# A change to a kernel

A Trainium2 kernel in raw Bass. Each change is traced through the code before it is run; then its result is given, and at the end why.

## The inputs

From the reference program:

~~~python
D_MODEL = 1024
BATCH = 1
SEQ = 256
DEPTH = 2
GRID_W = 64
CTX_LEN = 256
HEAD_DIM = 64
ATTN_SCALE = HEAD_DIM ** -0.5
BLOCK = 128
N_MIX_HEADS = D_MODEL // HEAD_DIM
A_HEADS = N_MIX_HEADS // 2
A_KV_HEADS = A_HEADS // 4
A_WINDOW = 128
B_HEADS = N_MIX_HEADS - A_HEADS
NA_KH_MAX = 8
NA_KW = 16
NA_QCOLS = 16
NA_KCOLS = 32
C_HEADS = D_MODEL // (2 * HEAD_DIM)
C_VDIM = 2 * HEAD_DIM
ROPE_THETA = 10000.0
ROPE_AXIS_DIM = HEAD_DIM // 2
FF_DIM = 256 * math.ceil(8 * D_MODEL / (3 * 256))
N_EXPERTS = 8
TOP_K = 2
EXPERT_FF = 7 * D_MODEL // 2
LN_EPS = 1e-5
N_EVEN = (DEPTH + 1) // 2
N_ODD = DEPTH // 2
DN_ALPHA = (2 * DEPTH) ** 0.25
DN_BETA = (8 * DEPTH) ** -0.25
MASK_VALUE = -1e30
A_Q = A_HEADS * HEAD_DIM
A_KV = A_KV_HEADS * HEAD_DIM
B_W = B_HEADS * HEAD_DIM
AB_SPLITS = [A_Q, A_Q + A_KV, A_Q + 2 * A_KV, A_Q + 2 * A_KV + B_W, A_Q + 2 * A_KV + 2 * B_W]
AB_IN = A_Q + 2 * A_KV + 3 * B_W
AB_OUT = A_Q + B_W
C_QK = C_HEADS * 2 * HEAD_DIM
~~~

The reference program's inputs, by name, type and shape:

~~~text
x: float32 [1, 256, 1024]
c: float32 [1, 1024]
ctx: float32 [1, 256, 1024]
c_ctx: float32 [1024]
w_mod: float32 [2, 1024, 6144]
b_mod: float32 [2, 6144]
ln_g: float32 [2, 2, 1024]
ln_b: float32 [2, 2, 1024]
w_in_ab: float32 [1, 1024, 2304]
w_out_ab: float32 [1, 1024, 1024]
sink_a: float32 [1, 8]
rpb_b: float32 [1, 8, 15, 31]
w_in_c: float32 [1, 1024, 3072]
w_out_c: float32 [1, 1024, 1024]
lam_c: float32 [1, 4, 64]
subln_c: float32 [1, 128]
w_ffn_up: float32 [1, 1024, 5632]
w_ffn_down: float32 [1, 2816, 1024]
w_router: float32 [1, 1024, 8]
w_exp_up: float32 [1, 8, 1024, 7168]
w_exp_down: float32 [1, 8, 3584, 1024]
~~~

## The kernel

This version passes the check below. Parts that the changes do not touch are left out, as marked.

~~~python
import math
from contextlib import ExitStack
import numpy as np
import concourse.bass as bass
from concourse import mybir
F32 = mybir.dt.float32
F32R = mybir.dt.float32r
U32 = mybir.dt.uint32
I32 = mybir.dt.int32
ALU = mybir.AluOpType
ACT = mybir.ActivationFunctionType
AX = mybir.AxisListType
P = 128
D = 1024
KT = D // P
SEQ = 256
CTX = 256
BLK = 4
TOK = BLK * P
DEPTH = 2
# ... lines 21 to 31 left out
FT = FF // P
DU = 1 + (FT - 2) // 4
# ... lines 34 to 37 left out
ALPHA = (2 * DEPTH) ** 0.25
SCALE = HD ** -0.5
# ... lines 40 to 56 stand in the diff
PARTS = SEQ // LANE
NC = NE * PARTS
# ... lines 59 to 63 left out
def shape_constants():
    cn = np.zeros((P, C_ALL), np.float32)
# ... lines 66 to 83 left out
    half = HD // 2
    inv = np.float32(10000.0) ** (-np.arange(0, half, 2, dtype=np.float32) / np.float32(half))
    ar = (t // GRID_W).astype(np.float32)[:, None] * inv
    ac = (t % GRID_W).astype(np.float32)[:, None] * inv
    ang = np.concatenate([ar, ar, ac, ac], -1).astype(np.float32)
# ... lines 89 to 96 stand in the diff
    cm = np.zeros((P, CM_ALL), np.float32)
    cm[:, M_TRI:M_TRI + P] = np.triu(np.ones((P, P), np.float32), 1)
    cm[:, M_IOTA:M_IOTA + BIG] = np.arange(BIG, dtype=np.float32)
    cm[:, M_I32:M_I32 + P] = np.arange(P) % LANE
    cm[:, M_ONE:M_ONE + P] = 1.0
    cm[:, M_SUM:M_SUM + LANE] = np.tile(np.eye(LANE, dtype=np.float32), (P // LANE, 1))
# ... lines 103 to 116 left out
def trunk(nc, x, ctx_in, vecs, consts, item_consts, w_mod, ln_g, ln_b, w_in_ab, w_out_ab, sink_a, rpb, w_in_c,
          w_out_c, lam_c, subln, w_up, w_down, w_router, w_eup, w_edown, out):
    ctx = ExitStack()
    with ctx:
# ... lines 121 to 125 left out
        K = 1024
# ... lines 127 to 129 left out
        ROWS_AT = sb("ROWS_AT", [P, KT, TOK], F32, 32 * K)
# ... lines 131 to 133 left out
        CN = sb("CN", [P, C_ALL], F32, 112 * K)
# ... lines 135 to 137 left out
        VT = sb("VT", [P, 160], F32, o); o += 640
        ST = sb("ST", [P, KT, LANE], F32, o); o += 1024
        MODC = sb("MODC", [P, DEPTH, 48, 2], F32, o); o += 768
# ... lines 141 to 148 left out
        ROWS_PRE = sb("ROWS_PRE", [P, 2, 512], F32, R0 + 58 * K)
# ... lines 150 to 156 left out
        S = sb("S", [P, 2, 4, 512], F32, R0 + 58 * K)
# ... lines 158 to 202 left out
        BACKR = sb("BACKR", [P, 5, 2 * P], F32R, 112 * K + 512)
# ... lines 204 to 258 left out
        GW = SM[:, 224:240].rearrange("p (b e) -> p b e", b=2)
        SLOTW = lambda n: SM[:, 368 + n:369 + n]
# ... lines 261 to 270 stand in the diff
        def move_chunk(w, n0, kh):
            chunks.append(("m", w[kh * 512:(kh + 1) * 512, n0:n0 + 512].rearrange("(k p) n -> p k n", p=P)))
        wi = w_in_ab[0]
        for n0 in (0, 256, 512, 768, 1024, 1280, 1536):
            stat_chunk(wi, n0)
        move_chunk(wi, 1792, 0)
        move_chunk(wi, 1792, 1)
        C_OUT0 = len(chunks)
# ... lines 279 to 285 left out
        C_DN = len(chunks)
        units = [(nh, u, 2 if u == 0 else 4, 0 if u == 0 else 4 * u - 2) for nh in range(2) for u in range(DU)]
# ... lines 288 to 303 left out
        m_next = 0
        for part in (("mod", 0), ("mod", 1), ("mod", 2), ("weight", 0), ("mod", 3), ("weight", 1),
                     ("mod", 4), ("mod", 5), ("mod", 6), ("mod", 7)):
            loads.append(part)
# ... lines 308 to 322 stand in the diff
            return RAW[:, pos[kind, c] % RING, :]
        def landed(kind, c):
            if (kind, c) in early:
                return s_early[c], 16
            return s_landed[pos[kind, c] % RING], 16 * (pos[kind, c] // RING + 1)
        def kview(kind, t):
            k = {"s": 8, "m": 4, "h": 2}[kind]
            return t[:, 0:CW // 2 if kind == "h" else CW].rearrange("p (k n) -> p k n", k=k)
# ... lines 331 to 340 left out
        s_modused = sem("mod_chunk_used")
# ... lines 342 to 348 left out
        s_modrow = sem("mod_row_copied")
        s_modcol = sem("mod_columns_in_psum")
        s_modc = sem("mod_columns_ready")
# ... lines 352 to 456 left out
        s_lam = sem("lambda_exp_input")
        s_lame = sem("lambda_exp_done")
# ... lines 459 to 465 stand in the diff
        def n_keys(l, b):
            return CTX if l == 0 and b < 2 else TOK
        def pts_before(gi):
            return 4 * gi if gi <= NG0 else 4 * NG0 + 2 * (gi - NG0)
# ... lines 470 to 596 left out
        def _(sp):
            sp.dma_start(VR[:, :], vecs[0:112, :]).then_inc(s_const, 16)
            sp.dma_start(VRN[:, :], vecs[112:160, :]).then_inc(s_const, 16)
            sp.dma_start(CN[:, :], consts).then_inc(s_const, 16)
            def load_tokens(half):
                cols = slice(half * 512, (half + 1) * 512)
                for b in range(2):
                    sp.dma_start(X[:, b, cols], ctx_in[0, b * P:(b + 1) * P, cols]).then_inc(s_x[half], 16)
# ... lines 605 to 612 stand in the diff
                    before, cb = order_of[pos[what, c] - RING]
                    sp.wait_ge(s_lo if before == "weight" else s_modused, cb + 1)
                if what == "mod":
                    load_mod(c)
                else:
                    kind, src = chunks[c]
                    sp.dma_start(kview(kind, raw(what, c)), src).then_inc(landed(what, c)[0], 16)
                if (what, c) == ("weight", 1):
                    load_tokens(1)
            sp.wait_ge(s_lo, C_MOE)
            sp.wait_ge(s_tab, 1)
            def load_experts(i, phase):
                e = {}
                for q, (who, what, st, h) in enumerate(order):
# ... lines 627 to 631 left out
                    if q >= MRING or not isinstance(i, int):
                        sp.wait_ge(*chunk_used(q - MRING, i))
# ... lines 634 to 637 left out
                    sp.dma_start(expert_raw(q), src.rearrange("e p n -> p (e n)")).then_inc(s_mland[q % MRING], 16)
# ... lines 639 to 644 left out
            sp.wait_ge(*chunk_used(2 - MRING, last_i + 1))
            sp.dma_start(LNR3[:, 0, :], ln_g[1, 1].partition_broadcast(P)).then_inc(s_lnr3, 16)
            sp.dma_start(LNR3[:, 1, :], ln_b[1, 1].partition_broadcast(P)).then_inc(s_lnr3, 16)
            for n, (b, half) in enumerate(((2, 0), (2, 1), (3, 0), (3, 1))):
                cols = slice(half * 512, (half + 1) * 512)
                sp.wait_ge(s_fin, n + 1)
                sp.dma_start(out[0, (b - 2) * P:(b - 1) * P, cols], X[:, b, cols]).then_inc(s_out, 16)
            sp.wait_ge(s_out, 64)
        @block.gpsimd
        def _(gp):
            gp.memset(ZP[:, :], 0.0).then_inc(s_zp, 1)
            gp.memset(ZERO[:, :], 0.0).then_inc(s_zero, 1)
            gp.memset(ST[:, :, 2:LANE], 0.0).then_inc(s_stz, 1)
            gp.dma_start(SINK[:, :], sink_a[0].partition_broadcast(P)).then_inc(s_small, 16)
            gp.dma_start(LAMP[:, :], lam_c[0].rearrange("a b -> (a b)").partition_broadcast(P)).then_inc(s_small, 16)
            gp.dma_start(SUBC[:, :], subln[0].rearrange("(p o) -> p o", o=1)).then_inc(s_small, 16)
            gp.wait_ge(s_zp, 1)
            for h in range(B_HEADS):
# ... lines 663 to 669 stand in the diff
            fb = fbias.rearrange("(h r) c z -> r h (c z)", h=B_HEADS)
            for r in range(ROWS):
# ... lines 672 to 677 left out
            for p in range(3):
                if p % 2 == 0:
                    gp.wait_ge(s_otr, 16 if p == 0 else 20)
                else:
                    gp.wait_ge(s_ln, ln_before[p])
                gp.dma_start(LNR[:, 0, :], ln_g[p // 2, p % 2].partition_broadcast(P)).then_inc(s_lnr, 16)
                gp.dma_start(LNR[:, 1, :], ln_b[p // 2, p % 2].partition_broadcast(P)).then_inc(s_lnr, 16)
                if p == 2:
                    gp.dma_start(CM[:, :], item_consts).then_inc(s_cm, 16)
                    gp.memset(WR[:, :, :], 0.0).then_inc(s_wz, 1)
                    gp.wait_ge(s_wz, 1)
                    gp.dma_start(WR[:, :, 0:NE], w_router[0].rearrange("(k p) e -> p k e", p=P)).then_inc(s_wr, 16)
            for b in (2, 3):
                xb = X[:, b, :]
                gp.wait_ge(s_lnr, 96)
                gp.wait_ge(s_xh, ln_before[2] + b - 1)
                gp.wait_ge(s_hps, h_before[3] + 2 * (b - 1))
                gp.tensor_tensor(xb, xb, LNR[:, 0, :], ALU.mult).then_inc(s_gpx, 1)
                gp.wait_ge(s_gpx, b - 1)
                gp.tensor_tensor(xb, xb, LNR[:, 1, :], ALU.add).then_inc(s_ln, 1)
            gp.wait_ge(s_sel, 1)
            for part in range(4):
                gp.memset(ACC[part][:, :], 0.0).then_inc(s_ini, 1)
        @block.tensor
        def _(pe):
            mm = nc.tensor.matmul
            def mm3(ps, ah, al, bh, bl, start, stop):
                mm(ps, ah, bh, start=start, stop=False)
                mm(ps, ah, bl, start=False, stop=False)
                return mm(ps, al, bh, start=False, stop=stop)
# ... lines 708 to 726 stand in the diff
                    pe.wait_ge(s_x[dt // 4], 64)
                    if dt >= 6:
# ... lines 729 to 733 left out
            def first_half(t, w, j, ks):
                for k in ks:
                    if t == 0:
                        pe.wait_ge(s_hr, k + 1)
                    cols = slice(j * P, (j + 1) * P)
                    mm3(PS[:, tile_bank(0, t), :], kview("s", WH[:, w, :])[:, k, cols], kview("s", WL[:, w, :])[:, k, cols],
                        HH[:, k, :], HL[:, k, :], k == 0, False)
# ... lines 741 to 770 stand in the diff
                pe.wait_ge(s_ln, ln_before[h])
                for dt in range(KT):
# ... lines 773 to 786 left out
            def h_halves():
                for n, b in enumerate(ln_blocks(0)):
# ... lines 789 to 794 left out
                    for dt in range(KT):
                        bank, at = half_place(1, turn, dt)
                        last = nc.tensor.transpose(PS[:, bank, at + j * P:at + (j + 1) * P],
                                                   X[:, b, dt * P:(dt + 1) * P], ident)
                        if j == 1:
                            last.then_inc(s_hps, 1)
# ... lines 801 to 808 stand in the diff
                    last = nc.tensor.transpose(PS[:, bank, at + n * P:at + (n + 1) * P],
                                               X[:, ln_blocks(1)[n], dt * P:(dt + 1) * P], ident)
                    if n == 1:
                        last.then_inc(s_hps, 1)
            def turn_context(part):
# ... lines 814 to 818 left out
                for dt in range(4 * part, 4 * part + 4):
                    bank, at = half_place(2, 1, dt)
# ... lines 821 to 824 left out
            def early_pair(ps, h, w, q, toks):
# ... lines 826 to 828 left out
                for j in range(2):
                    cols = slice(j * P, (j + 1) * P)
# ... lines 831 to 839 left out
            def gates(p):
                l, seg = p // 2, 2 if p % 2 == 0 else 5
# ... lines 842 to 929 left out
            def attention0():
# ... lines 931 to 966 left out
                scores(1, *gs[1], range(4))
# ... lines 968 to 983 stand in the diff
                        scores(i + 2, *gs[i + 2], (2, 3))
                    weigh(i, b, g, 0)
                    weigh(i, b, g, 1)
            def attention1():
# ... lines 988 to 1008 left out
                def weigh(i):
# ... lines 1010 to 1012 left out
                    pe.wait_ge(s_otr, NG0)
# ... lines 1014 to 1020 left out
                def turn_block(q):
                    pe.wait_ge(s_ob, q + 1)
                    pe.wait_ge(s_exp, 4 * (NG0 + NG1))
# ... lines 1024 to 1030 left out
                for i in range(NG1):
                    turn(i)
                    if i + 2 < NG1:
                        scores(i + 2)
# ... lines 1035 to 1048 stand in the diff
                        pe.wait_ge(s_gate, 4 if l == 0 else 10)
                    for kh in range(2):
                        w = split_ready(c)
                        for b in ln_blocks(2 * l):
                            if l == 1 and nh == 0:
                                pe.wait_ge(s_otr, NG0 + 2 * (b - 2) + kh + 1)
# ... lines 1055 to 1064 left out
            def ffn():
# ... lines 1066 to 1091 left out
                for i, (nh, u, nk, k0) in enumerate(units):
                    w = split_ready(c)
# ... lines 1094 to 1100 stand in the diff
                        for k in range(nk):
                            last = mm3(PS[:, y_bank(1, nh, b), :], down_hi(i)[:, k, tk], down_lo(i)[:, k, tk],
                                       kview(kind, WH[:, w, :])[:, k, :], kview(kind, WL[:, w, :])[:, k, :],
                                       u == 0 and k == 0, u == DU - 1 and k == nk - 1)
                        if u == DU - 1:
                            last.then_inc(s_dn, 1)
                        if (nh, u) == (1, DU - 1) and n >= 2:
                            turn_latents(n - 2)
                    if u < DU - 1:
                        last.then_inc(s_dn, 1)
# ... lines 1111 to 1136 stand in the diff
                for k in (0, 4, 1, 5, 2, 6, 3, 7):
                    if k < 4:
# ... lines 1139 to 1162 left out
                mm(PS[:, 2, 8:16], one, MASKS[:, 0, :], start=False, stop=True).then_inc(s_rk, 1)
                pe.wait_ge(s_pr, 1)
                mm(PS[0:NC, 3, 16:24], one[0:NC, 0:NC], CMPR, start=True, stop=True).then_inc(s_nd, 1)
                pe.wait_ge(s_pp, 1)
                mm(PS[0:NC, 3, 24:25], tri[0:NC, 0:NC], PRES, start=True, stop=True).then_inc(s_ix, 1)
# ... lines 1168 to 1195 left out
            def scatter_split(bank, b, n, start):
                hi = YAH[:, n, :] if n < 2 else YSH[:, n - 2, :]
                lo = YLO[:, n, :] if n < 4 else YLX[:, :]
                at = BACKR[:, n, b * P:(b + 1) * P]
# ... lines 1200 to 1214 left out
            def experts():
# ... lines 1216 to 1224 left out
                def phases(i):
                    first = isinstance(i, int)
# ... lines 1227 to 1436 left out
        def _(act):
            fn = nc.scalar.activation
            done = [0]
            def split(upto):
                for c in range(done[0], min(upto, C_MOE)):
                    act.wait_ge(*landed("weight", c))
                    if c >= 2:
                        act.wait_ge(*used[c - 2])
                    fn(WH[:, c % 2, 0:width(c)], raw("weight", c)[:, 0:width(c)], ACT.Copy).then_inc(s_hi, 1)
                    done[0] = c + 1
# ... lines 1447 to 1455 stand in the diff
                    act.wait_ge(s_hps, dt + 1)
                    fn(F[:, dt, :], PS[:, token_bank(dt), :], ACT.Copy).then_inc(s_xt, 1)
            def modulate_first(half):
                act.wait_ge(s_xt, 4 * half + 4)
                act.wait_ge(s_modc, half + 1)
                for dt in (4 * half + 2, 4 * half + 3):
                    for s, lo in ((1, 0), (0, CTX)):
                        last = fn(F[:, dt, lo:lo + 256], F[:, dt, lo:lo + 256], ACT.Identity,
# ... lines 1464 to 1481 stand in the diff
                        if h == 3 and s == 1:
                            continue
                        last = fn(F[:, dt, lo:lo + 256], PS[:, dt % 4, lo:lo + 256], ACT.Identity,
                                  bias=MODC[:, l, seg * 8 + dt, s:s + 1],
                                  scale=MODC[:, l, (seg + 1) * 8 + dt, s:s + 1])
                    last.then_inc(s_hf, 1)
            def h_router():
                act.wait_ge(s_modf, 1)
                act.wait_ge(s_hps, h_before[3] + 3)
                for dt in range(4):
                    fn(F[:, dt, CTX:TOK].rearrange("p (b q) -> p b q", b=2), PS[:, 0:2, dt * P:(dt + 1) * P],
                       ACT.Identity, bias=MODF[:, 0, dt:dt + 1], scale=MODF[:, 1, dt:dt + 1]).then_inc(s_hf, 1)
            def project(l):
                t = 0 if l == 0 else NT0
                for c, tiles in projection(l):
# ... lines 1497 to 1499 left out
                    for cols, dst in tiles:
# ... lines 1501 to 1507 left out
                        else:
                            fn(dst, PS[:, tile_bank(l, t), cols], ACT.Copy).then_inc(s_qdr, 1)
# ... lines 1510 to 1512 left out
            def attention0():
# ... lines 1514 to 1524 left out
                def block_hi(i):
                    b, g = gs[i]
                    act.wait_ge(s_ops, 2 * i + 2)
                    fn(HH[:, 2 * g:2 * g + 2, b * P:(b + 1) * P],
                       PS[:, 4 + i % 2, 0:256].rearrange("p (j q) -> p j q", j=2), ACT.Copy).then_inc(s_oth, 1)
# ... lines 1530 to 1534 left out
                for i, (b, g) in enumerate(gs):
# ... lines 1536 to 1540 left out
                    for j in range(4):
                        n = 4 * i + j
                        act.wait_ge(s_ptp, n + 1)
# ... lines 1544 to 1551 stand in the diff
                    gi = NG0 + i
                    for j in range(4):
                        act.wait_ge(s_nm, NG0 + 4 * i + j + 1)
                        fn(S[:, gi % 2, j, :], PS[:, S1_BANKS[j], :], ACT.Exp, bias=NM(gi)[:, j:j + 1],
                           scale=SCALE, accum_out=SU(gi)[:, j:j + 1]).then_inc(s_exp, 1)
                def turned(i):
                    for j in range(2):
                        n = pts_before(NG0 + i) + j
                        act.wait_ge(s_ptp, n + 1)
                        fn(PT[:, n % 2, :], PS[:, 2 + n % 2, :], ACT.Copy).then_inc(s_ptc, 1)
                def squares(i):
                    q, g = i // 4, i % 4
                    act.wait_ge(s_osb, i + 1)
                    for h in range(2):
                        at = 2 * g + h
                        fn(TQ[:, :], osb1(q)[:, at * P:(at + 1) * P], ACT.Square,
                           accum_out=SS(q)[:, at:at + 1]).then_inc(s_sqa, 1)
# ... lines 1569 to 1614 left out
            def modulate(h, turn, dts):
                l, seg = h // 2, 3 * (h % 2)
                half, toks = half_tokens(h, turn)
                for dt in dts:
                    act.wait_ge(s_hps, h_before[h] + turn * KT + min(dt // 2 * 2 + 2, KT))
                    bank, at = half_place(h, turn, dt)
                    fn(F[:, dt, toks], PS[:, bank, at:at + CTX], ACT.Identity,
                       bias=MODC[:, l, seg * 8 + dt, 1 - half:2 - half],
# ... lines 1623 to 1664 left out
            def product_hi(i):
                nh, u, nk, k0 = units[i]
                if i >= 2:
                    act.wait_ge(*used[C_DN + i - 2])
                act.wait_ge(s_mul, min(k0 + nk, FT))
                fn(down_hi(i)[:, 0:nk, :], GT[:, k0:k0 + nk, :], ACT.Copy).then_inc(s_gh, 1)
# ... lines 1671 to 1682 left out
                    for i in range(2):
                        product_hi(i)
# ... lines 1685 to 1695 stand in the diff
            root_table()
            norm_latents()
# ... lines 1698 to 1700 left out
            fn(LSUM[:, :], PS[:, 4, 0:SEQ], ACT.Copy).then_inc(s_ll, 1)
# ... lines 1702 to 1705 left out
            def gathered(i, dt):
                act.wait_ge(s_gat, i * KT + (dt + 1))
                ps = PS[:, 7 if dt % 2 == 0 else 1, 0:SLOTS]
                shift, scale = MODC[:, 1, 24 + dt, 0:1], MODC[:, 1, 32 + dt, 0:1]
                fn(FE[:, dt, :], ps[:, 0:BIG], ACT.Identity, bias=shift, scale=scale)
                fn(FS[:, dt, :], ps[:, BIG:SLOTS], ACT.Identity, bias=shift, scale=scale).then_inc(s_gev, 1)
            def gathered_hi(i, kh):
                act.wait_ge(s_gev, i * KT + 4 * (kh + 1))
                half = slice(4 * kh, 4 * kh + 4)
                fn(HE[:, half, :], FE[:, half, :], ACT.Copy).then_inc(s_heh, 1)
            def out_one(j, nh, i):
                if j == "big":
                    act.wait_ge(s_bused, i * BPI + (4 * NST + (nh + 1) * NST))
                    for s in range(2):
                        fn(YA[:, s, :], PS[:, 2 * nh + s, :], ACT.Copy).then_inc(s_y, 1)
                else:
                    act.wait_ge(*small_used(j, "d", NST - 1, nh, i))
                    fn(YS[:, j, :], PS[:, 4 + j, :], ACT.Copy).then_inc(s_y, 1)
            def out_first_half(j, i):
                act.wait_ge(s_back01, 1)
                if j == "big":
                    act.wait_ge(s_bused, i * BPI + 5 * NST)
                    for s in range(2):
                        fn(YAH[:, s, :], PS[:, s, :], ACT.Identity, bias=SM[:, 373:374], scale=SLOTW(s)).then_inc(s_y, 1)
# ... lines 1730 to 1745 left out
            for kh in range(2):
                for dt in (4 * kh, 4 * kh + 1):
                    act.wait_ge(s_gat, 4 * kh + 2)
                    fn(FE[:, dt, :], PS[:, dt // 2, dt % 2 * BIG:(dt % 2 + 1) * BIG], ACT.Identity,
                       bias=MODC[:, 1, 24 + dt, 0:1], scale=MODC[:, 1, 32 + dt, 0:1]).then_inc(s_gev, 2)
# ... lines 1751 to 1856 left out
        def _(dve):
# ... lines 1858 to 1874 left out
            v.tensor_copy(VT[:, :], PS[:, 7, 0:160]).then_inc(s_vtc, 1)
            dve.wait_ge(s_vtc, 1)
            for l in range(DEPTH):
# ... lines 1878 to 1898 stand in the diff
                    if j < 2:
                        for s, lo in ((1, 0), (0, CTX)):
                            last = v.tensor_scalar(F[:, dt, lo:lo + 256], F[:, dt, lo:lo + 256], MODC[:, 0, 8 + dt, s:s + 1],
                                                   MODC[:, 0, dt, s:s + 1], ALU.mult, ALU.add)
                        link(last)
                    else:
                        dve.wait_ge(s_hf, 4 * half + 2 * (j - 1))
                    link(v.tensor_copy(HH[:, dt, :], F[:, dt, :]))
# ... lines 1907 to 1918 stand in the diff
            dve.wait_ge(s_small, 48)
# ... lines 1920 to 1945 left out
            def spread(p, b):
# ... lines 1947 to 1950 left out
                v.tensor_tensor(xb, xb, LNR[:, 1, :], ALU.add).then_inc(s_ln, 1)
# ... lines 1952 to 1962 left out
            def attention0():
# ... lines 1964 to 1966 left out
                def front(gi, b, g):
                    nk = n_keys(0, b)
                    two = b >= 2
                    for j in range(4):
# ... lines 1971 to 1975 left out
                        if two:
                            add = CN[:, C_MA + (b - 2) * SEQ:C_MA + (b - 1) * SEQ] if g < 2 else \
# ... lines 1978 to 2024 left out
                link(v.tensor_scalar(LAM, LAM, -LAM_INIT, None, ALU.add))
                for i, (b, g) in enumerate(gs):
# ... lines 2027 to 2039 stand in the diff
                def front(i):
                    gi = NG0 + i
# ... lines 2042 to 2059 left out
                def back(i):
                    gi, g = NG0 + i, i % 4
                    dve.wait_ge(s_ops, 2 * NG0 + i + 1)
                    r = RI(gi).rearrange("p (h i) -> p h i", i=2)
                    v.tensor_tensor(osb1(i // 4)[:, g * 256:(g + 1) * 256].rearrange("p (h d) -> p h d", h=2),
                                    PS[:, 4 + i % 2, 0:256].rearrange("p (h d) -> p h d", h=2),
                                    r[:, :, 0:1].to_broadcast([P, 2, P]), ALU.mult).then_inc(s_osb, 1)
                def mean_squares(q):
                    dve.wait_ge(s_sqa, 8 * (q + 1))
                    v.tensor_scalar(SS(q), SS(q), 1.0 / P, EPS, ALU.mult, ALU.add).then_inc(s_ssq, 1)
# ... lines 2070 to 2234 left out
            product_lo(1)
            for i in range(len(units)):
# ... lines 2237 to 2252 stand in the diff
            v.memset(SM[:, 244:245], 0.0).then_inc(s_blo, BPI)
            v.memset(SM[:, 245:246], 0.0).then_inc(s_y, 10)
# ... lines 2255 to 2264 left out
            v.tensor_tensor(MASKS, OH[:, :, 0, :], OH[:, :, 1, :], ALU.add).then_inc(s_rm, 1)
            dve.wait_ge(s_rm, 1)
            parts = lambda m: m.rearrange("p b (e t) -> p b e t", t=PARTS)
            v.tensor_copy(parts(MASKP), MASKS.unsqueeze(3).to_broadcast([P, 2, NE, PARTS])).then_inc(s_rm, 1)
# ... lines 2269 to 2351 left out
            def first_half_lo(n, i):
                dve.wait_ge(s_y, i * 10 + 10 + (3, 4, 1, 2, 5)[n])
                ps = PS[:, n, :] if n < 2 else PS[:, 2 + n, :]
# ... lines 2355 to 2362 left out
            def last_sums(i):
# ... lines 2364 to 2384 left out
                for n in range(2):
# ... lines 2386 to 2389 left out
                    for h in range(2):
                        cols = slice(h * 512, (h + 1) * 512)
# ... lines 2392 to 2416 left out
            def phases(i):
                first = isinstance(i, int)
# ... lines 2419 to 2509 left out
INPUTS = ["x", "ctx", "vecs", "consts", "item_consts", "w_mod", "ln_g", "ln_b", "w_in_ab", "w_out_ab", "sink_a", "rpb_b",
          "w_in_c", "w_out_c", "lam_c", "subln_c", "w_ffn_up", "w_ffn_down", "w_router", "w_exp_up", "w_exp_down"]
# ... lines 2512 to 2517 stand in the diff
    given = {k: np.ascontiguousarray(v) for k, v in inputs.items()}
    given["vecs"] = np.concatenate([given["b_mod"].reshape(-1, P), given["c"].reshape(-1, P),
# ... lines 2520 to 2526 stand in the diff
    given["item_consts"] = item_constants()
    nc = bacc.Bacc("TRN2", target_bir_lowering=False, num_devices=1)
# ... lines 2529 to 2536 left out
~~~

## The check

Each version is built for the chip and then run in the instruction-level simulator with its race detector on. The run must end, and the outputs must be finite and agree with the reference within bounds. A version can fail by a data race, a semaphore race, a deadlock, NaN or inf, wrong values, a read of memory that it has not written, or a refusal by the build. The simulator fills memory that was never written with NaN and refuses most reads of bytes that still belong to an earlier tile.

## Change 1, to the kernel above

~~~diff
--- before.py
+++ after.py
@@ -40,17 +40,18 @@
 MASK = -1e30 / SCALE
 LAM_INIT = 0.8 - 0.6 * math.exp(-0.3)
 CW = 2048
-NB_MOD = 6 * D // 512
-N_MOD = NB_MOD * 2
-MOD_PRE, MOD_ATT, MOD_DOWN = 4, 13, (5, 2)
+MOD_UNITS = 12
+MQ = 4
+MOD_PRE, MOD_ATT, MOD_DOWN = 2, 7, 2
+MOD_LAST = MOD_PRE + MOD_ATT + MOD_DOWN
 LANE = 32
 RING = 4
 MRING = 8
 DR = 2 * ROWS - 1
 DC = 2 * NKW - 1
 ZL = 2 * GRID_W - 1
-C_ID, C_ROT, C_MA, C_MB, C_COS, C_SIN, C_IOTA, C_ADD = 0, 128, 256, 768, 832, 1088, 1344, 1352
-C_ALL = 1354
+C_ID, C_ROT, C_MA, C_MB, C_COS, C_SIN, C_IOTA = 0, 128, 256, 768, 832, 1088, 1344
+C_ALL = 1352
 NS = 3
 BIG = 2 * P
 SLOTS = BIG + NS * LANE
@@ -89,8 +90,6 @@
     ang = np.concatenate([ang, ang], -1).T
     cn[:, C_COS:C_COS + SEQ] = np.cos(ang)
     cn[:, C_SIN:C_SIN + SEQ] = np.sin(ang)
-    for j in range(0, P, LANE):
-        cn[j:j + 2, C_ADD:C_ADD + 2] = np.eye(2, dtype=np.float32)
     cn[:, C_IOTA:C_IOTA + 8] = np.arange(8, dtype=np.float32)
     return cn
 def item_constants():
@@ -261,10 +260,22 @@
         PS = ctx.enter_context(nc.psum_tensor("PS", [P, 8, 512], F32))
         fbias = nc.dram_tensor("bias_rows", [B_HEADS * DR, GRID_W, ZL], F32, kind="Internal").ap()
         ident = CN[:, C_ID:C_ID + P]
-        def mod_row(n):
-            if n < MOD_PRE:
-                return ROWS_PRE[:, n % 2, :].rearrange("p (j q) -> p j q", j=4)
-            return ROWS_AT[:, n % 2 * 4:n % 2 * 4 + 4, TOK - P:TOK]
+        def mod_row(u):
+            if u < MOD_PRE:
+                return ROWS_PRE[:, u, 0:256].rearrange("p (h q) -> p h q", h=2)
+            return ROWS_AT[:, 4 + u % 2 * 2:6 + u % 2 * 2, TOK - P:TOK]
+        def mod_place(u):
+            if u < MOD_PRE:
+                return 6 + u, 0
+            if u < MOD_PRE + MOD_ATT:
+                return 7, u % 2 * 256
+            return (0, u % 2 * 256) if u < MOD_LAST else (4, 0)
+        def column_place(u):
+            if u < MOD_PRE:
+                return 2 + u, 0
+            if u < MOD_PRE + MOD_ATT:
+                return 6, 0
+            return (2, u % 2 * 256) if u < MOD_LAST else (6, 0)
         chunks = []
         def stat_chunk(w, n0):
             chunks.append(("s", w[:, n0:n0 + 256].rearrange("(k p) n -> p k n", p=P)))
@@ -308,15 +319,13 @@
             m_next += part[0] == "mod"
         for c in range(2, C_MOE):
             loads.append(("weight", c))
-            rows_here = {C_OUT0: MOD_ATT, C_DN + DU + 2: 1, C_DN + DU + 3: 1}.get(c, int(C_DN < c <= C_DN + MOD_DOWN[0]))
-            for _ in range(2 * rows_here):
+            chunks_here = {C_OUT0: MQ * MOD_ATT, C_DN + DU + 2: 2, C_DN + DU + 3: 2}
+            for _ in range(chunks_here.get(c, 2 * (C_DN < c <= C_DN + 2 * MOD_DOWN))):
                 loads.append(("mod", m_next))
                 m_next += 1
-        assert m_next == DEPTH * N_MOD
+        assert m_next == MOD_UNITS * MQ
         early = [("weight", 0), ("weight", 1)]
         pos = {key: i for i, key in enumerate(key for key in loads if key not in early)}
-        def mod_block(n):
-            return (0, 2, 1, 3)[n] if n < MOD_PRE else n % NB_MOD
         def raw(kind, c):
             if (kind, c) in early:
                 return RAWF[:, c, :]
@@ -459,7 +468,7 @@
         s_dve = sem("vector_chain")
         groups = [[(b, g) for b in range(4) for g in range(4)], [(b, g) for b in (2, 3) for g in range(4)]]
         NG0 = len(groups[0])
-        assert MOD_ATT <= NG0 - 3 and MOD_PRE + MOD_ATT + sum(MOD_DOWN) == DEPTH * NB_MOD
+        assert 2 * MOD_ATT <= NG0 - 2 and MOD_LAST + 1 == MOD_UNITS
         g_base = [0, NG0]
         pt_base = [0, 4 * NG0]
         NPT = 4 * NG0 + 2 * len(groups[1])
@@ -605,8 +614,7 @@
                     sp.dma_start(X[:, 2 + b, cols], x[0, b * P:(b + 1) * P, cols]).then_inc(s_x[half], 16)
             load_tokens(0)
             def load_mod(m):
-                l, nb, kh = m // N_MOD, mod_block(m // 2), m % 2
-                sp.dma_start(raw("mod", m), w_mod[l, nb, kh]).then_inc(landed("mod", m)[0], 16)
+                sp.dma_start(raw("mod", m), w_mod[m // MQ, m % MQ]).then_inc(landed("mod", m)[0], 16)
             order_of = {v: k for k, v in pos.items()}
             for what, c in loads:
                 if (what, c) not in early and pos[what, c] >= RING:
@@ -663,7 +671,7 @@
                 gp.dma_start(ZP[h * DR:(h + 1) * DR, GRID_W - NKW:GRID_W - NKW + DC],
                              rpb[0, h, KH_MAX - ROWS:KH_MAX - ROWS + DR]).then_inc(s_zpl, 16)
             gp.wait_ge(s_zpl, 16 * B_HEADS)
-            gp.wait_ge(s_modused, 2 * MOD_PRE)
+            gp.wait_ge(s_modused, MQ * MOD_PRE)
             rows = ZP[:, 0:ZL]
             gp.dma_start(fbias, rows.unsqueeze(1).to_broadcast([B_HEADS * DR, GRID_W, ZL])).then_inc(s_fb, 16)
             gp.wait_ge(s_fb, 16)
@@ -708,19 +716,21 @@
             pe.wait_ge(s_const, 48)
             nc.tensor.transpose(PS[:, 7, 0:112], VR[:, :], CN[0:112, C_ID:C_ID + 112])
             nc.tensor.transpose(PS[:, 7, 112:160], VRN[:, :], CN[0:48, C_ID:C_ID + 48]).then_inc(s_vt, 1)
-            def mod_columns(n, bank):
-                pe.wait_ge(s_modrow, n + 1)
-                for j in range(4):
-                    at = (mod_block(n) * 4 + j) * 2
-                    last = mm(PS[:, bank, at:at + 2], mod_row(n)[:, j, :], CN[:, C_ADD:C_ADD + 2],
-                              start=True, stop=True)
-                return last
-            def mod_half(n, kh, bank):
-                pe.wait_ge(*landed("mod", 2 * n + kh))
-                w = kview("m", raw("mod", 2 * n + kh))
-                for k in range(4):
-                    last = mm(PS[k * LANE:(k + 1) * LANE, bank, :], ST[:, kh * 4 + k, :], w[:, k, :],
-                              start=(kh == 0), stop=(kh == 1))
+            def mod_columns(u):
+                pe.wait_ge(s_modrow, u + 1)
+                bank, at = column_place(u)
+                for h in range(2):
+                    last = nc.tensor.transpose(PS[:, bank, at + h * P:at + (h + 1) * P], mod_row(u)[:, h, :], ident)
+                last.then_inc(s_modcol, 1)
+            def mod_chunk(m):
+                u, q = divmod(m, MQ)
+                bank, at = mod_place(u)
+                pe.wait_ge(*landed("mod", m))
+                w = raw("mod", m).rearrange("p (k j n) -> p k j n", k=2, j=4)
+                for k in range(2):
+                    for j in range(4):
+                        last = mm(PS[j * LANE:(j + 1) * LANE, bank, at:at + 256], ST[:, 2 * q + k, :], w[:, k, j, :],
+                                  start=(q == 0 and k == 0), stop=(q == MQ - 1 and k == 1))
                 last.then_inc(s_modused, 1)
             def turn_tokens(dts):
                 for dt in dts:
@@ -741,30 +751,24 @@
             pe.wait_ge(s_silu, 2)
             pe.wait_ge(s_stz, 1)
             turn_tokens(range(0, 4))
-            mod_half(0, 0, 6)
-            mod_half(0, 1, 6)
-            mod_half(1, 0, 7)
-            mod_columns(0, 2)
-            mod_half(1, 1, 7)
-            mod_columns(1, 2).then_inc(s_modcol, 1)
+            for m in range(MQ):
+                mod_chunk(m)
+            mod_columns(0)
             pe.wait_ge(s_lo, 1)
             first_half(0, 0, 0, range(0, 2))
-            pe.wait_ge(s_modrow, 1)
-            mod_half(2, 0, 6)
+            mod_chunk(MQ)
             first_half(0, 0, 0, range(2, 4))
-            mod_half(2, 1, 6)
+            mod_chunk(MQ + 1)
             pe.wait_ge(s_modc, 1)
             turn_tokens(range(4, 6))
             first_half(1, 0, 1, range(0, 4))
             turn_tokens(range(6, KT))
-            pe.wait_ge(s_modrow, 2)
-            mod_half(3, 0, 7)
-            mod_half(3, 1, 7)
+            mod_chunk(MQ + 2)
+            mod_chunk(MQ + 3)
             pe.wait_ge(s_lo, 2)
             first_half(2, 1, 0, range(0, 4))
             pe.wait_ge(s_xt, KT)
-            mod_columns(2, 3)
-            mod_columns(3, 3).then_inc(s_modcol, 1)
+            mod_columns(1)
             first_half(3, 1, 1, range(0, 4))
             def h_phase(h):
                 bs = ln_blocks(h) if h == 3 else (0, 1, 2, 3)
@@ -801,8 +805,8 @@
             def turn_latents(n):
                 if n == 0:
                     pe.wait_ge(s_yread, y_read[1] + 4)
-                    pe.wait_ge(s_modrow, DEPTH * NB_MOD)
-                    pe.wait_ge(s_modc, 4 + MOD_ATT)
+                    pe.wait_ge(s_modrow, MOD_UNITS)
+                    pe.wait_ge(s_modc, MOD_UNITS)
                 pe.wait_ge(s_xh, ln_before[1] + n + 1)
                 for dt in range(KT):
                     bank, at = half_place(2, 0, dt)
@@ -968,16 +972,15 @@
                 for i, (b, g) in enumerate(gs):
                     if i + 2 < len(gs):
                         scores(i + 2, *gs[i + 2], (0, 1))
-                    if 1 <= i <= MOD_ATT:
-                        if i >= 2:
-                            pe.wait_ge(s_modc, i + 1)
-                        mod_columns(MOD_PRE + i - 1, 6).then_inc(s_modcol, 1)
-                    if i < MOD_ATT:
-                        mod_half(MOD_PRE + i, 0, 7)
+                    if i % 2 == 0 and 2 <= i <= 2 * MOD_ATT:
+                        u = MOD_PRE + i // 2 - 1
+                        pe.wait_ge(s_modc, u)
+                        mod_columns(u)
+                    if i < 2 * MOD_ATT:
+                        mod_chunk(MQ * MOD_PRE + 2 * i)
+                        mod_chunk(MQ * MOD_PRE + 2 * i + 1)
                     turn(i, b, g, 0)
                     turn(i, b, g, 1)
-                    if i < MOD_ATT:
-                        mod_half(MOD_PRE + i, 1, 7)
                     turn(i, b, g, 2)
                     turn(i, b, g, 3)
                     if i + 2 < len(gs):
@@ -1035,14 +1038,14 @@
                     weigh(i)
                 turn_block(0)
                 pe.wait_ge(s_osb, NG1)
-                pe.wait_ge(s_modc, 4 + MOD_ATT)
+                pe.wait_ge(s_modc, MOD_UNITS)
                 gates(2)
                 turn_block(1)
             def project_out(l):
                 c = C_OUT0 if l == 0 else C_OUT1
                 if l == 0:
                     pe.wait_ge(s_otr, NG0)
-                    pe.wait_ge(s_modc, 2 + MOD_ATT)
+                    pe.wait_ge(s_modc, MOD_PRE + MOD_ATT)
                     gates(0)
                 for nh in range(2):
                     if nh == 1:
@@ -1094,7 +1097,7 @@
                     pe.wait_ge(s_gl, i + 1)
                     if i == DU:
                         pe.wait_ge(s_gate, 8)
-                        pe.wait_ge(s_modc, 3 + MOD_ATT)
+                        pe.wait_ge(s_modc, MOD_LAST)
                     kind = chunks[c][0]
                     for n, b in enumerate(ln_blocks(1)):
                         tk = slice(b * P, (b + 1) * P)
@@ -1111,26 +1114,18 @@
                     if i == 0:
                         pe.wait_ge(s_mul, FT)
                         gates(1)
-                    if 1 <= i <= MOD_DOWN[0]:
-                        n = MOD_PRE + MOD_ATT + i - 1
+                    if 1 <= i <= 2 * MOD_DOWN:
                         pe.wait_ge(s_gate, 8)
-                        if i >= 3:
-                            pe.wait_ge(s_modrow, n - 1)
-                        for kh in range(2):
-                            mod_half(n, kh, i % 2)
-                        if i >= 2:
-                            mod_columns(n - 1, 2)
-                        if i == MOD_DOWN[0]:
-                            mod_columns(n, 2).then_inc(s_modcol, 1)
-                    if DU + 2 <= i < DU + 2 + MOD_DOWN[1]:
-                        n = DEPTH * NB_MOD - MOD_DOWN[1] + i - DU - 2
+                        for n in range(2):
+                            mod_chunk(MQ * (MOD_PRE + MOD_ATT) + 2 * (i - 1) + n)
+                    if i in (3, 5):
+                        mod_columns(MOD_PRE + MOD_ATT + i // 2 - 1)
+                    if i in (DU + 2, DU + 3):
                         pe.wait_ge(s_yread, y_read[1] + 3)
-                        for kh in range(2):
-                            mod_half(n, kh, 4 + n % 2)
-                    if DU + 3 <= i < DU + 3 + MOD_DOWN[1]:
-                        last = mod_columns(DEPTH * NB_MOD - MOD_DOWN[1] + i - DU - 3, 6)
-                        if i == DU + 2 + MOD_DOWN[1]:
-                            last.then_inc(s_modcol, 1)
+                        for n in range(2):
+                            mod_chunk(MQ * MOD_LAST + 2 * (i - DU - 2) + n)
+                    if i == DU + 4:
+                        mod_columns(MOD_LAST)
                     c += 1
             def router():
                 pe.wait_ge(s_wr, 16)
@@ -1447,9 +1442,10 @@
             act.wait_ge(s_vtc, 1)
             for s in range(2):
                 fn(ST[:, :, s], VT[:, 96 + 8 * s:104 + 8 * s], ACT.Silu).then_inc(s_silu, 1)
-            def mod_row_out(n, bank):
-                act.wait_ge(s_modused, 2 * n + 2)
-                fn(mod_row(n), PS[:, bank, :].rearrange("p (j q) -> p j q", j=4), ACT.Copy)\
+            def mod_row_out(u):
+                bank, at = mod_place(u)
+                act.wait_ge(s_modused, MQ * u + MQ)
+                fn(mod_row(u), PS[:, bank, at:at + 256].rearrange("p (h q) -> p h q", h=2), ACT.Copy)\
                     .then_inc(s_modrow, 1)
             def tokens_out(dts):
                 for dt in dts:
@@ -1464,18 +1460,16 @@
                                   bias=MODC[:, 0, dt, s:s + 1], scale=MODC[:, 0, 8 + dt, s:s + 1])
                     last.then_inc(s_hf, 2)
             tokens_out(range(0, 4))
-            mod_row_out(0, 6)
             split(1)
-            mod_row_out(1, 7)
+            mod_row_out(0)
             modulate_first(0)
             split(2)
-            mod_row_out(2, 6)
             tokens_out(range(4, KT))
-            mod_row_out(3, 7)
+            mod_row_out(1)
             modulate_first(1)
             def h_phase(h):
                 l, seg = h // 2, 3 * (h % 2)
-                act.wait_ge(s_modc, 4 + MOD_ATT)
+                act.wait_ge(s_modc, MOD_UNITS)
                 for dt in range(KT):
                     act.wait_ge(s_hps, h_before[h] + dt + 1)
                     for s, lo in ((1, 0), (0, CTX)):
@@ -1544,8 +1538,8 @@
                         if i >= 1 and j % 2 == 0:
                             act.wait_ge(s_ops, 2 * (i - 1) + j // 2 + 1)
                         fn(PT0[:, j, 0:nk], PS[:, 2 + n % 2, 0:nk], ACT.Copy).then_inc(s_ptc, 1)
-                    if i < MOD_ATT:
-                        mod_row_out(MOD_PRE + i, 7)
+                    if i % 2 == 1 and i < 2 * MOD_ATT:
+                        mod_row_out(MOD_PRE + i // 2)
                     block_hi(i)
             def attention1():
                 def exps(i):
@@ -1685,11 +1679,10 @@
             for i in range(len(units)):
                 if i == 0:
                     gates(1)
-                if 1 <= i <= MOD_DOWN[0]:
-                    mod_row_out(MOD_PRE + MOD_ATT + i - 1, i % 2)
-                if DU + 2 <= i < DU + 2 + MOD_DOWN[1]:
-                    n = DEPTH * NB_MOD - MOD_DOWN[1] + i - DU - 2
-                    mod_row_out(n, 4 + n % 2)
+                if i in (2, 4):
+                    mod_row_out(MOD_PRE + MOD_ATT + i // 2 - 1)
+                if i == DU + 3:
+                    mod_row_out(MOD_LAST)
                 split(min(C_DN + i + 3, C_IN1 + 1))
                 if i + 2 < len(units):
                     product_hi(i + 2)
@@ -1878,21 +1871,19 @@
                 for seg in (1, 4):
                     at = VT[:, l * 48 + seg * 8:l * 48 + seg * 8 + 8]
                     link(v.tensor_scalar(at, at, 1.0, None, ALU.add))
-            mod_batches = [0]
-            def mod_columns(n0, n1, bank):
-                mod_batches[0] += 1
-                dve.wait_ge(s_modcol, mod_batches[0])
-                l, nb = divmod(n0, NB_MOD)
-                nb, ne = nb * 4, (nb + n1 - n0) * 4
-                ps = PS[:, bank, nb * 2:ne * 2].rearrange("p (n s) -> p n s", s=2)
-                v.tensor_tensor(MODC[:, l, nb:ne, :], ps, VT[:, l * 48 + nb:l * 48 + ne].unsqueeze(2)
-                                .to_broadcast([P, ne - nb, 2]), ALU.add).then_inc(s_modc, 1)
-            def first_columns(half, bank):
-                mod_batches[0] += 1
-                dve.wait_ge(s_modcol, mod_batches[0])
-                pick = lambda t, s: t.rearrange("p (g a k s) -> p g a k s", g=2, a=2, s=s)[:, :, half, :, :]
-                v.tensor_tensor(pick(MODC[:, 0, 0:16, :].rearrange("p n s -> p (n s)"), 2), pick(PS[:, bank, 0:32], 2),
-                                pick(VT[:, 0:16], 1).to_broadcast([P, 2, 4, 2]), ALU.add).then_inc(s_modc, 1)
+            def mod_columns(u):
+                dve.wait_ge(s_modcol, u + 1)
+                bank, at = column_place(u)
+                ps = PS[:, bank, at:at + 256].rearrange("p (h j q) -> p h j q", h=2, j=4)[:, :, :, 0:2]
+                if u < MOD_PRE:
+                    cols = MODC[:, 0, 0:16, :].rearrange("p (h u j) s -> p h u j s", h=2, u=2)[:, :, u, :, :]
+                    bias = VT[:, 0:16].rearrange("p (h u j) -> p h u j", h=2, u=2)[:, :, u, :]
+                else:
+                    l, seg = divmod(u, 6)
+                    cols = MODC[:, l, seg * 8:seg * 8 + 8, :].rearrange("p (h j) s -> p h j s", h=2)
+                    at = l * 48 + seg * 8
+                    bias = VT[:, at:at + 8].rearrange("p (h j) -> p h j", h=2)
+                v.tensor_tensor(cols, ps, bias.unsqueeze(3).to_broadcast([P, 2, 4, 2]), ALU.add).then_inc(s_modc, 1)
             def first_split(half):
                 for j in range(4):
                     dt = 4 * half + j
@@ -1907,12 +1898,12 @@
                     v.tensor_tensor(HL[:, dt, :], F[:, dt, :], HH[:, dt, :].bitcast(F32),
                                     ALU.subtract).then_inc(s_hr, 1)
             split(1)
-            first_columns(0, 2)
+            mod_columns(0)
             dve.wait_ge(s_modc, 1)
             dve.wait_ge(s_xt, 4)
             first_split(0)
             split(2)
-            first_columns(1, 3)
+            mod_columns(1)
             dve.wait_ge(s_modc, 2)
             dve.wait_ge(s_xt, KT)
             first_split(1)
@@ -2027,13 +2018,12 @@
                     if i + 1 < len(gs):
                         front(i + 1, *gs[i + 1])
                     normalise(i)
-                    if 1 <= i <= MOD_ATT:
-                        n = MOD_PRE + i - 1
-                        mod_columns(n, n + 1, 6)
+                    if i % 2 == 0 and 2 <= i <= 2 * MOD_ATT:
+                        mod_columns(MOD_PRE + i // 2 - 1)
                     if i >= 1:
                         block_lo(i - 1)
                 block_lo(NG0 - 1)
-                dve.wait_ge(s_modc, 2 + MOD_ATT)
+                dve.wait_ge(s_modc, MOD_PRE + MOD_ATT)
                 fold(0, 3, 0)
                 fold(1, 0, 1).then_inc(s_fold, 1)
             def attention1():
@@ -2237,16 +2227,14 @@
                 split(min(C_DN + i + 3, C_IN1 + 1))
                 if i + 2 < len(units):
                     product_lo(i + 2)
-                if i == MOD_DOWN[0] - 1:
-                    n = MOD_PRE + MOD_ATT
-                    mod_columns(n, n + MOD_DOWN[0], 2)
+                if i in (4, 5):
+                    mod_columns(MOD_PRE + MOD_ATT + i - 4)
                 if i == DU:
                     dve.wait_ge(s_ln, 4)
                     residual(1, 0)
                 if i == DU + 3:
-                    n = DEPTH * NB_MOD
-                    mod_columns(n - MOD_DOWN[1], n, 6)
-                    dve.wait_ge(s_modc, 3 + MOD_ATT)
+                    mod_columns(MOD_LAST)
+                    dve.wait_ge(s_modc, MOD_LAST)
                     fold_router()
             norm_latents()
             mixer(1)
@@ -2512,6 +2500,11 @@
 def in_chunks(w, axes):
     w = w.transpose(axes)
     return np.ascontiguousarray(w).reshape(*w.shape[:-2], CW)
+def mod_chunks(w):
+    w = w.reshape(DEPTH, MQ, 2, P, 6, 2, 4, P)
+    first = w[0, :, :, :, 0:2].swapaxes(3, 4)
+    units = np.concatenate([first, w[0, :, :, :, 2:6], w[1]], axis=3)
+    return np.ascontiguousarray(units.transpose(3, 0, 2, 1, 5, 4, 6)).reshape(MOD_UNITS, MQ, P, CW)
 def kernel(**inputs):
     import concourse.bacc as bacc
     from concourse.bass_utils import run_bass_kernel_spmd
@@ -2520,7 +2513,7 @@
                                     given["c_ctx"].reshape(-1, P)]
                                    + [given[n][l, j].reshape(-1, P) for l, j in ((0, 0), (0, 1), (1, 0))
                                       for n in ("ln_g", "ln_b")], axis=0)
-    given["w_mod"] = in_chunks(given["w_mod"].reshape(DEPTH, 2, 4, P, NB_MOD, 512), (0, 4, 1, 3, 2, 5))
+    given["w_mod"] = mod_chunks(given["w_mod"])
     given["w_exp_up"] = in_chunks(given["w_exp_up"].reshape(NE, 2, 4, P, 2, EFF // 512, 512), (0, 4, 5, 1, 3, 2, 6))
     given["w_exp_down"] = in_chunks(given["w_exp_down"].reshape(NE, EFF // 512, 4, P, 2, 512), (0, 4, 1, 3, 2, 5))
     given["consts"] = shape_constants()
~~~

### Trace

1. Hunks in order.
- Constants: 12 units of `MQ = 4` chunks; `MOD_PRE, MOD_ATT, MOD_DOWN = 2, 7, 2`; `MOD_LAST = 11`; `C_ADD` removed, `C_ALL` 1352.
- `mod_row` is now [P,2,128]; `mod_place` and `column_place` give PSUM bank and column offset.
- Load order: 28 mod chunks after `C_OUT0`, two after each of C_DN+1..4, C_DN+DU+2 and C_DN+DU+3. New asserts, `load_mod`, gpsimd wait on `s_modused` 8.
- PE: `mod_columns` transposes; `mod_chunk` is 8 matmuls of 256 columns; start-up, attention0 and ffn schedules are redone; `s_modc` thresholds change.
- ACT: `mod_row_out(u)` and its call sites.
- DVE: one `mod_columns(u)` for each unit.
- Host: `mod_chunks`.

2. Counts. Chunks total 8+28+8+4 = 48 = 12·4. NG0 = 16, so 14 ≤ 14 holds. `s_modc` rises by one per unit to 12. The old total was 2+13+1+1 = 17 = `4 + MOD_ATT`, now `MOD_UNITS`; old 15 becomes 9 and old 16 becomes 11. The mapping is consistent, and the gpsimd wait is 8 in both versions.

3. Values. The host axes are (l, q, k, p, seg, h, j, c). After the transpose (3,0,2,1,5,4,6) a chunk is (p, k, j, h, c), 2·4·2·128 = 2048, which matches `p (k j n)` with n = 256. Chunk q, k pairs with `ST[:, 2*q+k, :]`. Quadrant j, row s holds output column h·512+j·128+c, and the transpose places it at partition c, column h·128+j·32+s. DVE reads `(h j q)[..., 0:2]` into index seg·8+h·4+j, the right tile. For units 0 and 1, `swapaxes(3, 4)` makes the unit the half and h the segment, matching `(h u j)`. Units 2..5 are layer 0, segments 2..5, and units 6..11 are layer 1, as `divmod(u, 6)` gives. All 128 partitions are written, because each matmul takes all 32 lanes of `ST`, of which 2..31 are zeroed.

4. Accumulation. Each quadrant gets `start` only at q = 0, k = 0. The Trainium skill, "PSUM — Partial Sum Buffer", states that the first matmul of a group clears the written-bits of the whole bank in the quadrants it writes, not the data. Units sharing bank 7 or bank 0 are issued one after the other, and matmuls complete in program order on TensorE, so unit u+1 clears bits only after unit u is complete. In the printed lines no other matmul targets banks 6 or 7 between `mod_chunk(MQ)` and `mod_chunk(MQ + 3)` unless `token_bank` or `tile_bank` does. Those are left out.

5. Start-up order. PE `mod_columns(0)` waits `s_modrow` 1. ACT now runs `split(1)` before `mod_row_out(0)`; that needs only the early weight 0 landing. Weight 0 is issued after mod 2 and mod 3 follows, within the ring of 4. Mods 4..7 wait `s_modused` 1..4, which PE gives before that point. DVE `split(1)` gives `s_lo` 1 and no cycle forms. Unit 1 in bank 7 follows the DVE read of `PS[:, 7, 0:160]` through `s_vtc` and `s_silu`. Is ACT's read of bank 6 (unit 0) ordered before later writes? PE has passed `s_modrow` 1 in `mod_columns(0)`, which closes it.

6. attention0, bank 7. Trip 0: chunks 8, 9, unit 2, columns 0:256. Trip 1: chunks 10, 11, after which `s_modused` = 12 and ACT at its trip 1 reads those columns. Trip 2: `mod_columns(2)` waits `s_modc` 2 and `s_modrow` 3, and only then chunks 12, 13 write columns 256:512. At every even trip from 2 to 12 the `s_modrow` wait stands before the next unit's first matmul, and before trip 0 `mod_columns(1)` has waited `s_modrow` 2, so ACT's read and PE's write of bank 7 do not overlap. Trip 13 ends unit 8 and trip 14 runs `mod_columns(8)`. Bank 6: PE waits `s_modc` u before overwriting, which is DVE's read of unit u−1. `mod_row(u)` reuses the rows of u−2; ACT waits `s_modused` 4u+4, which PE raises after the transposes of u−2, on in-order matmuls. The rows stay within `ROWS_AT[:, 4:8]`, a subset of the old range.

7. ffn, bank 0. `mod_place(9)` = (0, 256) and `mod_place(10)` = (0, 0). FF = 256·11 = 2816, FT = 22, DU = 6. PE i = 1: chunks 36, 37; i = 2: chunks 38, 39, `s_modused` = 40. ACT at `i == 2` runs `mod_row_out(9)`: it waits 40 and reads `PS[:, 0, 256:512]` on all quadrants. PE i = 3, in code order: down matmuls, `pe.wait_ge(s_gate, 8)`, `mod_chunk(40)`, `mod_chunk(41)` into `PS[.., 0, 0:256]`, and only after that `mod_columns(9)` with its `s_modrow` 10 wait. Does anything order ACT's read of bank 0 before chunk 40? The old `pe.wait_ge(s_modrow, n - 1)` is removed, and the old code alternated banks 0 and 1.
 Indirect routes: PE trip 3 waits `s_gl` 4 and `split_ready(C_DN+3)`. ACT's `product_hi(3)` runs at its trip 1, and `split(C_DN+1+3)` at trip 1 covers chunks up to C_DN+3. Both come before `mod_row_out(9)` at trip 2, so they say nothing about it. Chunk 40's DMA waits on the load four places back in the ring: the order is w(DN+1), 36, 37, w(DN+2), 38, 39, w(DN+3), 40, so four back is w(DN+2), with `s_lo` C_DN+3, split at trip 0. Chunk 41: four back is 38, a PE increment. No printed wait orders the ACT read of bank 0 against chunks 40 and 41. The columns are disjoint, but the same skill page states that two engines on one bank and quadrant collide even on disjoint columns. This is a bank conflict that nothing orders.

8. Bank 2 in ffn. `column_place(9)` = (2, 256) and `column_place(10)` = (2, 0). PE `mod_columns(10)` at i = 5 waits only `s_modrow` 11. DVE reads unit 9 from bank 2 at its trip 4. PE trip 5 waits `s_gl` 6, given by `product_lo(5)` at DVE trip 3, and the split of C_DN+5, also at trip 3. ACT's `mod_row_out(10)` at trip 4 follows `product_hi(5)` and `split(C_DN+6)` of trip 3, which wait on PE. No `s_modc` 10 wait precedes the transposes, so a second unordered pair exists on bank 2.

9. Tail. At `i == DU` PE waits `s_modc` 11, which orders DVE's reads of bank 2 and, through `s_modrow` 11, ACT's reads of bank 0. Unit 11 uses bank 4 at i = 8, 9 after `s_yread`; ACT reads it at trip 9; PE transposes to bank 6 at i = 10. DVE waits `s_modcol` 12 at its trip 9, as the old code did for its last batch. PE trip 10 needs `s_gl` 11 and the split of C_DN+10, both from DVE trip 8, so no cycle forms. `fold_router` waits only 11 as before; its body is left out.

10. Weighing. Counts, layout and accumulation close, and no deadlock appears. Two cross-engine same-bank pairs in the ffn have no order in the printed lines: first ACT's read of bank 0 against chunks 40 and 41, then DVE's read of bank 2 against `mod_columns(10)`. The bytes are disjoint, so the result depends on the detector judging PSUM by bank; if it goes by address, the version passes. The forecast is a PSUM bank conflict, met first on bank 0 at ffn trip 3.

Verdict before the run: it fails with a data race (chance of passing: 30 in 100).

### Result

The version failed with a data race.

~~~text
PsumBankConflict: PSUM bank conflict (core 0): PE WRITE(PS) and the earlier Activation READ(PS) both use PSUM bank 0, partitions 0-31, and nothing orders them: the earlier instruction is Activation instruction #303 and engine PE is only synchronized with Activation instructions through #302.
Prior Instruction I-13640 : ACT Activation wait:S[mod_chunk_used]>=40 out=[dt.float32@ROWS_AT_52_set+3456:[[4096, 128], [512, 2], [1, 128]]] in=[dt.float32@PS_set+256:[[4096, 128], [1, 256]], 0, 1, 0] func=ActivationFunctionType.Copy  update:S[mod_row_copied]++1
Current Instruction I-6434 :  PE Matmult wait:S[raw_landed1]>=320 out=[dt.float32@PS_set:[[4096, 32], [1, 256]]] in=[dt.float32@RAW_53_set+2048:[[8192, 128], [1, 256]], dt.float32@ST_59_set:[[256, 128], [1, 32]]] start_tensor_calc=True stop_tensor_calc=False tile_size=(128, 32) tile_position=(0, 0) 
~~~

## Trying a fix

Step 7 found it: Activation #303 is `mod_row_out(9)`, and the PE write is chunk 40, synchronized only through #302. `s_modrow` 10 must be awaited before that chunk, so `mod_columns(9)` moves ahead. Step 8's bank 2 pair gets `s_modc` 10 before `mod_columns(10)`.

~~~diff
--- before.py
+++ after.py
@@ -1115,10 +1115,12 @@
                         pe.wait_ge(s_mul, FT)
                         gates(1)
+                    if i in (3, 5):
+                        n = MOD_PRE + MOD_ATT + i // 2 - 1
+                        pe.wait_ge(s_modc, n)
+                        mod_columns(n)
                     if 1 <= i <= 2 * MOD_DOWN:
                         pe.wait_ge(s_gate, 8)
                         for n in range(2):
                             mod_chunk(MQ * (MOD_PRE + MOD_ATT) + 2 * (i - 1) + n)
-                    if i in (3, 5):
-                        mod_columns(MOD_PRE + MOD_ATT + i // 2 - 1)
                     if i in (DU + 2, DU + 3):
                         pe.wait_ge(s_yread, y_read[1] + 3)
~~~

At PE trip 3 `s_modrow` 10 now precedes chunk 40, and at trip 5 `s_modc` 10 precedes the second transposes into bank 2. ACT trip 2 and DVE trip 4 need only PE trips already finished, including the ring loads, so no cycle appears in the printed lines. The counts are unchanged. The remaining risk is the unit 11 tail, whose bank use rests partly on left-out lines; passing is likely. Chance of passing: 85 in 100.

The patched version passed the check.

The run confirms that awaiting `s_modrow` 10 before chunk 40 removes the reported conflict, though the patched version was not run on a chip. The patch cures the fault. The `s_modc` 10 wait is not proven alone. Given up is any overlap of chunk 40 with ScalarE's read; alternating banks, as the removed `mod_half(n, kh, i % 2)` did, would be another way to mend it.

## Why change 1 failed

Rule, from the Trainium skill, "PSUM — Partial Sum Buffer": two engines on one bank and quadrant need an order even on disjoint columns.

Before the change, TensorE's `ffn` code waited for `s_modrow` `n - 1` from trip 3 on, before `mod_half` reused a bank. In bank 2, `s_modcol` rose once, after the fifth block, so VectorE read only after all its columns were written.

On a chip (not run), an overlap in time raises `PSUM_COLLISION` and the reader mostly gets wrong data, by that skill page.

The trace in hindsight. Step 7 decided it, naming the read of unit 9 and chunk 40 on bank 0. The result settles step 10's doubt: between two engines the detector judges PSUM by bank and quadrant, not by address. Step 8's second pair, VectorE's read of unit 9 against `mod_columns(10)` in bank 2, has no order in the printed lines but was not reported, as the bank 0 pair came first; the patched version orders it, and no run shows it alone. Steps 4 and 9 declared `token_bank`, `tile_bank` and `fold_router` left out. Steps 7 to 9 assumed what the unprinted `split_ready` waits on, and steps 8 and 9 that the unprinted `product_lo` raises `s_gl`; the message's #302 agrees with step 7.

To carry over. When a change packs two buffers into one PSUM bank and the same quadrants, find what orders each engine's accesses to one buffer against another engine's accesses to the other, in either direction; a wait placed after an access in its engine's code does not hold that access back.
